# Moving the transposition of x from the Tensor engine to staged copies, block-moving DMAs and Vector 32×32 transposes

A Trainium2 kernel in raw Bass, reviewed for correctness before it was run.

## The reference

~~~python
import jax, jax.numpy as jnp
from jax import lax
import numpy as np
D_MODEL = 2048
BATCH = 1
SEQ = 256
DEPTH = 1
CHUNK = 64
Q_BLOCK = 128
MEM_LEN = 256
EPS = 1e-6
CONV_WIDTH = 1024
SHORT_CONV_K = 3
DIFF_HEADS = 8
DIFF_QK_DIM = 64
DIFF_V_DIM = 2 * DIFF_QK_DIM
DIFF_QK_WIDTH = DIFF_HEADS * 2 * DIFF_QK_DIM
DIFF_WIDTH = DIFF_HEADS * DIFF_V_DIM
CROSS_HEADS = 4
CROSS_HEAD_DIM = 256
CROSS_WIDTH = CROSS_HEADS * CROSS_HEAD_DIM
N_BRANCH = 3
D_FF = 5632
FFN_CONV_K = 3
IN_SPLITS = (CONV_WIDTH, CONV_WIDTH, CONV_WIDTH, DIFF_QK_WIDTH, DIFF_QK_WIDTH, DIFF_WIDTH, CROSS_WIDTH)
IN_WIDTH = sum(IN_SPLITS)
IN_OFFSETS = tuple(int(o) for o in np.cumsum(IN_SPLITS)[:-1])
kernel_name = "hybrid_gated_conv_diffattn_memxattn_block"
def rmsnorm(x, g):
    xf = x.astype(jnp.float32)
    y = xf * lax.rsqrt(jnp.mean(xf * xf, axis=-1, keepdims=True) + EPS)
    return (y * g.astype(jnp.float32)).astype(x.dtype)
def causal_dwconv(u, w):
    k = w.shape[0]
    return lax.conv_general_dilated(
        u, w[:, None, :].astype(u.dtype), window_strides=(1,), padding=[(k - 1, 0)],
        dimension_numbers=("NWC", "WIO", "NWC"), feature_group_count=u.shape[-1])
def short_conv_mixer(b, c, v, conv_w):
    return b * causal_dwconv(c * v, conv_w)
def diff_attention(q, k, v, lq1, lk1, lq2, lk2, g_sub, lambda_init):
    bsz, seq = q.shape[0], q.shape[1]
    n_blocks = seq // Q_BLOCK
    lam = (jnp.exp(jnp.sum(lq1.astype(jnp.float32) * lk1.astype(jnp.float32)))
           - jnp.exp(jnp.sum(lq2.astype(jnp.float32) * lk2.astype(jnp.float32)))
           + lambda_init)
    qh = q.transpose(0, 2, 3, 1, 4)
    kh = k.transpose(0, 2, 3, 1, 4)
    vh = v.transpose(0, 2, 1, 3)
    q_blocks = jnp.moveaxis(
        qh.reshape(bsz, DIFF_HEADS, 2, n_blocks, Q_BLOCK, DIFF_QK_DIM), 3, 0)
    key_chunk = jnp.arange(seq, dtype=jnp.int32) // CHUNK
    scale = DIFF_QK_DIM ** -0.5
    def block(args):
        qb, start = args
        s = jnp.einsum("bhcqd,bhckd->bhcqk", qb, kh,
                       preferred_element_type=jnp.float32) * scale
        q_chunk = (start + jnp.arange(Q_BLOCK, dtype=jnp.int32)) // CHUNK
        mask = key_chunk[None, :] <= q_chunk[:, None]
        p = jax.nn.softmax(jnp.where(mask, s, -jnp.inf), axis=-1)
        a = p[:, :, 0] - lam * p[:, :, 1]
        return jnp.einsum("bhqk,bhkd->bhqd", a.astype(vh.dtype), vh)
    starts = jnp.arange(n_blocks, dtype=jnp.int32) * Q_BLOCK
    o = lax.map(block, (q_blocks, starts))
    o = o.transpose(1, 0, 3, 2, 4).reshape(bsz, seq, DIFF_HEADS, DIFF_V_DIM)
    o = rmsnorm(o, g_sub) * (1.0 - lambda_init)
    return o.reshape(bsz, seq, DIFF_WIDTH)
def memory_cross_attention(q, mem_n, w_kv):
    bsz, seq = q.shape[0], q.shape[1]
    kv = mem_n @ w_kv
    k, v = jnp.split(kv, 2, axis=-1)
    k = k.reshape(bsz, -1, CROSS_HEADS, CROSS_HEAD_DIM)
    v = v.reshape(bsz, -1, CROSS_HEADS, CROSS_HEAD_DIM)
    s = jnp.einsum("bqhd,bkhd->bhqk", q, k, preferred_element_type=jnp.float32) * CROSS_HEAD_DIM ** -0.5
    p = jax.nn.softmax(s, axis=-1)
    o = jnp.einsum("bhqk,bkhd->bqhd", p.astype(v.dtype), v)
    return o.reshape(bsz, seq, CROSS_WIDTH)
def setup_inputs(seed: int = 0) -> dict:
    key = jax.random.key(seed)
    ks = jax.random.split(key, 26)
    def nrm(k, shape, scale):
        return jax.random.normal(k, shape, jnp.float32) * scale
    def gain(k, shape):
        return 1.0 + 0.05 * jax.random.normal(k, shape, jnp.float32)
    L, D = DEPTH, D_MODEL
    return {
        "x": nrm(ks[0], (BATCH, SEQ, D), 1.0),
        "mem": nrm(ks[1], (BATCH, MEM_LEN, D), 1.0),
        "g_mix_pre": gain(ks[2], (L, D)),
        "w_in": nrm(ks[3], (L, D, IN_WIDTH), D ** -0.5),
        "w_gate": nrm(ks[4], (L, D, N_BRANCH * D), D ** -0.5),
        "b_gate": nrm(ks[5], (L, N_BRANCH * D), 0.02),
        "conv_w": nrm(ks[6], (L, SHORT_CONV_K, CONV_WIDTH), SHORT_CONV_K ** -0.5),
        "w_conv_out": nrm(ks[7], (L, CONV_WIDTH, D), CONV_WIDTH ** -0.5),
        "lambda_q1": nrm(ks[8], (L, DIFF_QK_DIM), 0.1),
        "lambda_k1": nrm(ks[9], (L, DIFF_QK_DIM), 0.1),
        "lambda_q2": nrm(ks[10], (L, DIFF_QK_DIM), 0.1),
        "lambda_k2": nrm(ks[11], (L, DIFF_QK_DIM), 0.1),
        "g_diff_sub": gain(ks[12], (L, DIFF_V_DIM)),
        "w_diff_out": nrm(ks[13], (L, DIFF_WIDTH, D), DIFF_WIDTH ** -0.5),
        "g_mem": gain(ks[14], (L, D)),
        "w_mem_kv": nrm(ks[15], (L, D, 2 * CROSS_WIDTH), D ** -0.5),
        "w_cross_out": nrm(ks[16], (L, CROSS_WIDTH, D), CROSS_WIDTH ** -0.5),
        "w_o": nrm(ks[17], (L, D, D), D ** -0.5),
        "g_mix_post": gain(ks[18], (L, D)),
        "g_ffn_pre": gain(ks[19], (L, D)),
        "w_up": nrm(ks[20], (L, D, 2 * D_FF), D ** -0.5),
        "ffn_conv_w": nrm(ks[21], (L, FFN_CONV_K, 2 * D_FF), FFN_CONV_K ** -0.5),
        "w_down": nrm(ks[22], (L, D_FF, D), D_FF ** -0.5),
        "g_ffn_post": gain(ks[23], (L, D)),
    }
def reference(x, mem, g_mix_pre, w_in, w_gate, b_gate, conv_w, w_conv_out,
              lambda_q1, lambda_k1, lambda_q2, lambda_k2, g_diff_sub, w_diff_out,
              g_mem, w_mem_kv, w_cross_out, w_o, g_mix_post,
              g_ffn_pre, w_up, ffn_conv_w, w_down, g_ffn_post):
    bsz, seq = x.shape[0], x.shape[1]
    for l in range(DEPTH):
        lambda_init = 0.8 - 0.6 * float(np.exp(-0.3 * l))
        h = rmsnorm(x, g_mix_pre[l])
        proj = h @ w_in[l]
        cb, cc, cv, dq, dk, dv, xq = jnp.split(proj, IN_OFFSETS, axis=-1)
        y_conv = short_conv_mixer(cb, cc, cv, conv_w[l]) @ w_conv_out[l]
        y_diff = diff_attention(
            dq.reshape(bsz, seq, DIFF_HEADS, 2, DIFF_QK_DIM),
            dk.reshape(bsz, seq, DIFF_HEADS, 2, DIFF_QK_DIM),
            dv.reshape(bsz, seq, DIFF_HEADS, DIFF_V_DIM),
            lambda_q1[l], lambda_k1[l], lambda_q2[l], lambda_k2[l],
            g_diff_sub[l], lambda_init) @ w_diff_out[l]
        y_cross = memory_cross_attention(
            xq.reshape(bsz, seq, CROSS_HEADS, CROSS_HEAD_DIM),
            rmsnorm(mem, g_mem[l]), w_mem_kv[l]) @ w_cross_out[l]
        gates = jax.nn.sigmoid(h @ w_gate[l] + b_gate[l])
        g_a, g_b, g_c = jnp.split(gates, N_BRANCH, axis=-1)
        merged = g_a * y_conv + g_b * y_diff + g_c * y_cross
        x = x + rmsnorm(merged @ w_o[l], g_mix_post[l])
        h = rmsnorm(x, g_ffn_pre[l])
        u = causal_dwconv(h @ w_up[l], ffn_conv_w[l])
        gate, val = jnp.split(u, 2, axis=-1)
        x = x + rmsnorm((jax.nn.silu(gate) * val) @ w_down[l], g_ffn_post[l])
    return x
_drawn_inputs = setup_inputs
def setup_inputs(seed=0):
    import zlib
    import numpy as np
    out = dict(_drawn_inputs(seed))
    spreads = {}
    factors = {'b_gate': 8.0, 'lambda_k1': 8.0, 'lambda_q2': 8.0, 'g_mem': 8.0}
    for name, (base, spread) in spreads.items():
        noise = np.random.default_rng([zlib.crc32(name.encode()), seed]).standard_normal(out[name].shape)
        drawn = base * np.exp(spread * noise) if base else spread * noise
        out[name] = __import__('jax').numpy.asarray(drawn.astype(out[name].dtype))
    for name, factor in factors.items():
        out[name] = (out[name] * factor).astype(out[name].dtype)
    return out
~~~

## The kernel before

This version passed the check below.

Parts that the change does not touch are left out, as marked.

~~~python
from contextlib import ExitStack
import concourse.bass as bass
from concourse import mybir
F32 = mybir.dt.float32
F32R = mybir.dt.float32r
ALU = mybir.AluOpType
ACT = mybir.ActivationFunctionType
AX = mybir.AxisListType
P = 128
NT = 2
TOK = NT * P
CW = 512
BPC = CW // P
KB = 2
RING = 4
EPS = 1e-6
LAMBDA_INIT = 0.8 - 0.6 * 1.0
AHEAD = 1
MID = [(0, 0), (0, 1), (0, 2), (0, 3), (1, 0), (1, 1), (1, 2), (1, 3)]
SQ = 32
WARM = 6
def build_block_kernel(nc, x, mem, g_mix_pre, w_in, w_gate, b_gate, conv_w, w_conv_out,
# ... lines 23 to 25 left out
    D = x.shape[2]
    CONV = conv_w.shape[2]
    FF = w_down.shape[1]
    CROSS = w_cross_out.shape[1]
    DIFF = w_diff_out.shape[1]
    DH, DQK = 8, 64
    CH, CHD = 4, CROSS // 4
    DK = D // P
    HK = CONV // P
    FK = FF // P
    NCH = D // CW
    NUP = FF // CW
    GATE_OF = (0, 2, 1)
    assert x.shape[1] == TOK and mem.shape[1] == TOK and DIFF == DH * P and CONV == DIFF == CROSS
    in_cols = {"cb": 0, "cc": CONV, "cv": 2 * CONV, "dq": 3 * CONV, "dk": 4 * CONV, "dv": 5 * CONV, "xq": 6 * CONV}
    proj = [("mv", 0), ("mv", 1), ("mk", 0), ("mk", 1), ("xq", 0), ("xq", 1),
            ("cc", 0), ("cv", 0), ("cc", 1), ("cv", 1), ("cb", 0), ("cb", 1),
            ("dq", 0), ("dq", 1), ("dk", 0), ("dk", 1), ("dv", 0), ("dv", 1)]
    NP = len(proj)
    turned = [p for p in proj if p[0] in ("mk", "xq", "cv", "cb", "dq", "dk")]
    TI = {p: k for k, p in enumerate(turned)}
    X_PREP = [(1, 7), (2, 7), (3, 7), (4, 5)]
    CROSS_STEP = 7
    T_MERGE = len(turned)
    CONVS = [p for p in turned if p[0] in ("cv", "cb")]
    R_MERGE = len(CONVS)
    MOVED = 16 * (P // SQ) ** 2
    CB = DK // KB
    OB = HK // KB
    DB = FK // KB
    DBV = -(-DB // RING) * RING
    SB = CB + OB
    N_BR = NP * CB
    N_O = N_BR + 3 * NCH * SB
    N_UP = N_O + NCH * CB
    N_DN = N_UP + 2 * NUP * CB
    E_BR = NP // 2
    E_O = E_BR + 3 * NCH
    E_UP = E_O + NCH // 2
    E_DN = E_UP + NUP
    with ExitStack() as ctx:
        def sem(name):
            return ctx.enter_context(nc.semaphore(name))
        K = 1024
        base = -(-nc.sbuf_base // 32) * 32
        CONST, CONST_SIZE = 48 * K, 3 * K + 512
        RA = CONST + CONST_SIZE
        RB = RA + 32 * K
        RD = RB + 32 * K
        RC = RD + 76 * K
        ctx.enter_context(nc.sbuf_tensor("arena", [P, (RC + 16 * K) // 4], F32))
# ... lines 77 to 91 left out
        NV = 2 * DK + 3 * HK + 1
# ... lines 93 to 121 left out
        table_warm = const("table_warm", [P, NT])
        g_pre_v, g_ffn_v = vecs[:, 0:DK], vecs[:, DK:2 * DK]
        taps_v = vecs[:, 2 * DK:2 * DK + 3 * HK]
        hT_hi = at("hT_hi", RA, [P, DK, TOK], F32R)
        hT_lo = at("hT_lo", RA + 16 * K, [P, DK, TOK], F32R)
        h2_hi, h2_lo = hT_hi, hT_lo
        y_down = at("y_down", RA, [P, NT, D])
        g_last = at("g_last", RA + 16 * K, [P, D])
# ... lines 130 to 132 left out
        kT = at("kT", RB + 8 * K, [P, HK, TOK])
        v_tok = at("v_tok", RB + 16 * K, [P, NT, DIFF])
        xqT = at("xqT", RB + 24 * K, [P, HK, TOK])
        mixT_hi = at("mixT_hi", RB, [P, DK, TOK], F32R)
        mixT_lo = at("mixT_lo", RB + 16 * K, [P, DK, TOK], F32R)
        mem_sb = at("mem_sb", RC, [P, NT, D])
        y_conv_hi = at("y_conv_hi", RC, [P, HK, TOK], F32R)
        y_conv_lo = at("y_conv_lo", RC + 8 * K, [P, HK, TOK], F32R)
        x_res = at("x_res", RC, [P, NT, D])
        x_sb = at("x_sb", RD, [P, NT, D])
        y_diff_hi = at("y_diff_hi", RD, [P, HK, TOK], F32R)
        y_diff_lo = at("y_diff_lo", RD + 8 * K, [P, HK, TOK], F32R)
        y_mix = at("y_mix", RD, [P, NT, D])
        mkT = at("mkT", RD + 16 * K, [P, HK, TOK])
        mv_tok = at("mv_tok", RD + 24 * K, [P, NT, CROSS])
        merged = at("merged", RD + 16 * K, [P, NT, D])
        stage = at("stage", RD + 32 * K, [P, NT, CW])
        y_cross_hi = at("y_cross_hi", RD + 36 * K, [P, HK, TOK], F32R)
        y_cross_lo = at("y_cross_lo", RD + 44 * K, [P, HK, TOK], F32R)
        g_post = at("g_post", RD + 36 * K, [P, D])
        merge_stage = at("merge_stage", RD + 32 * K, [P, P // SQ, BPC, NT, SQ])
        merge_moved = at("merge_moved", RD + 68 * K, [P, P // SQ, BPC * NT, SQ])
        merge_turned = at("merge_turned", RD + 72 * K, [P, BPC, TOK])
        proj_stage = at("proj_stage", RD + 32 * K, [P, P // SQ, BPC, NT, SQ])
        proj_moved = at("proj_moved", RD, [P, P // SQ, BPC * NT, SQ])
        proj_turned = at("proj_turned", RD + 8 * K, [P, BPC * NT, P])
        proj_ch = proj_turned.rearrange("p (b t) n -> p b (t n)", t=NT)
        cc_sb = at("cc_sb", RD + 52 * K, [P, NT, CW])
        convT = at("convT", RD + 56 * K, [P, HK, TOK])
        y_tmp = at("y_tmp", RD + 64 * K, [P, BPC, TOK])
        p_cross = at("p_cross", RD + 68 * K, [P, NT, TOK])
        p_crossT = at("p_crossT", RD + 70 * K, [P, NT, TOK])
        gmem_rows = at("gmem_rows", RD + 70 * K, [P, P])
        vec_rows = at("vec_rows", RD + 52 * K, [P, P])
        up_rows = at("up_rows", RD + 53 * K, [P, 3, P])
        lam_rows = at("lam_rows", RD + 55 * K, [P, 4, DQK])
        lam_prod = at("lam_prod", RD + 56 * K, [P, 2, DQK])
        gate_pre = at("gate_pre", RD + 52 * K, [P, NT, CW])
        gate_tanh = at("gate_tanh", RD + 56 * K, [P, NT, CW])
        gated = at("gated", RD + 60 * K, [P, NT, CW])
        bias_bc = at("bias_bc", RD + 64 * K, [P, CW])
# ... lines 174 to 191 left out
        PS = ctx.enter_context(nc.psum_tensor("PS", [P, 8, CW], F32))
        ACC = [PS[:, 0:2, :], PS[:, 2:4, :]]
        MID_T = [PS[:, 4 + p % 4, :].rearrange("p (b t) -> p b t", t=P) for p in range(len(MID))]
        TURN = PS[:, 4:6, :].rearrange("p b (c t) -> p (b c) t", t=TOK)
        SCORE = PS[:, 6:8, :]
        SCORE_T = PS[:, 6:8, :].rearrange("p b (c t) -> p (b c) t", t=TOK)
        mem_in = [sem(f"mem_in{g}") for g in range(NCH)]
        mem_first = sem("mem_first")
        x_in = [sem(f"x_in{g}") for g in range(NCH)]
        gmem_in, vec_in, lam_in, up_rows_in = (sem(n) for n in ("gmem_in", "vec_in", "lam_in", "up_rows_in"))
        bias_in, xres_in, gpost_in, glast_in = (sem(n) for n in ("bias_in", "xres_in", "gpost_in", "glast_in"))
        raw_in = [sem(f"raw_in{s}") for s in range(RING)]
        stream_pace = sem("stream_pace")
        norm_pace, act_pace = sem("norm_pace"), sem("act_pace")
        hi_ready = sem("hi_ready")
        lo_ready = sem("lo_ready")
        block_done = sem("block_done")
        evacuated = [sem("evacuated0"), sem("evacuated1")]
        ident_ready, zero_ready, const_turned, const_ready = (sem(n) for n in ("ident_ready", "zero_ready", "const_turned", "const_ready"))
        first_turned = sem("first_turned")
        first_hi = sem("first_hi")
        prep_turned, prep_hi, prep_lo = (sem(n) for n in ("prep_turned", "prep_hi", "prep_lo"))
        squares = sem("squares")
        rms_ready = sem("rms_ready")
        rms_mean = sem("rms_mean")
        lam_mul, lam_dot, lam_e, lam_ready = (sem(n) for n in ("lam_mul", "lam_dot", "lam_e", "lam_ready"))
        turned_done = sem("turned_done")
        turned_read = sem("turned_read")
        proj_in = sem("proj_in")
        merge_in = sem("merge_in")
        tap0, tap1 = sem("tap0"), sem("tap1")
        yconv_hi, yconv_lo = sem("yconv_hi"), sem("yconv_lo")
        x_scores, x_top, x_exp, x_norm, x_inv = (sem(n) for n in ("x_scores", "x_top", "x_exp", "x_norm", "x_inv"))
        x_pT, x_pT_sb, x_oT, x_hi, x_lo, x_max = (sem(n) for n in ("x_pT", "x_pT_sb", "x_oT", "x_hi", "x_lo", "x_max"))
        d_qk, d_scores, d_mask, d_max, d_top, d_exp = (sem(n) for n in ("d_qk", "d_scores", "d_mask", "d_max", "d_top", "d_exp"))
        d_inv, d_scaled, d_a, d_aT, d_aT_sb, d_o = (sem(n) for n in ("d_inv", "d_scaled", "d_a", "d_aT", "d_aT_sb", "d_o"))
        d_sq, d_ms, d_r, d_on, d_oT, d_hi, d_lo = (sem(n) for n in ("d_sq", "d_ms", "d_r", "d_on", "d_oT", "d_hi", "d_lo"))
        gate_ready, gated_sum, mix_hi = (sem(n) for n in ("gate_ready", "gated_sum", "mix_hi"))
        first_tile, mix_last = sem("first_tile"), sem("mix_last")
        mid_turned, mid_hi, mid_lo = (sem(n) for n in ("mid_turned", "mid_hi", "mid_lo"))
        up_out, up_turned, up_conv = (sem(n) for n in ("up_out", "up_squares", "up_conv"))
        up_in = [sem("up_in_gate"), sem("up_in_value")]
        mix_sq, mix_sum, x_new, h2_sq = (sem(n) for n in ("mix_sq", "mix_sum", "x_new", "h2_sq"))
        silu_done, prod_done, act_hi_done, act_lo_done = (sem(n) for n in ("silu_done", "prod_done", "act_hi_done", "act_lo_done"))
        down_first = sem("down_first")
        down_sq, down_y, down_sum, out_ready, out_stored = (sem(n) for n in ("down_sq", "down_y", "down_sum", "out_ready", "out_stored"))
        block = ctx.enter_context(nc.Block())
        def cols(w, k0, c0):
            return w[0, k0 * P:(k0 + KB) * P, bass.ds(c0, CW)].rearrange("(c p) n -> p c n", p=P)
        def gate_slot(j):
            return gate_conv[:, bass.ds(BPC * j, BPC), :]
# ... lines 243 to 250 left out
            return 4 * N_DN + 16 * (j * per_chunk + i // RING + 1)
        @block.sync
        def _(sp):
            def load(n, i, w, k0, c0):
                if not isinstance(n, int) or n + i >= RING:
                    sp.wait_ge(lo_ready, n + i - RING + 1)
                    if not isinstance(n, int):
                        sp.sem_inc(stream_pace, 1)
                sp.dma_start(raw[i % RING][:], cols(w, k0, c0)).then_inc(raw_in[i % RING], 16)
            def mem_columns(c0, c1, landed):
                sp.dma_start(mem_sb[:, :, c0:c1], mem[0, :, c0:c1].rearrange("(t p) n -> p t n", p=P)).then_inc(landed, 16)
            def constants():
                for dst, src in ((vec_rows[0:DK, :], g_mix_pre[0].rearrange("(b p) -> b p", p=P)),
                                 (vec_rows[DK:2 * DK, :], g_ffn_pre[0].rearrange("(b p) -> b p", p=P)),
                                 (vec_rows[2 * DK:2 * DK + 3 * HK, :], conv_w[0].rearrange("k (b p) -> (k b) p", p=P)),
                                 (vec_rows[2 * DK + 3 * HK:NV, :], g_diff_sub)):
                    sp.dma_start(dst, src).then_inc(vec_in, 16)
                sp.dma_start(up_rows[0:2 * FK, :, :], ffn_conv_w[0].rearrange("k (b p) -> b k p", p=P)).then_inc(up_rows_in, 16)
                for n, l in enumerate((lambda_q1, lambda_k1, lambda_q2, lambda_k2)):
                    sp.dma_start(lam_rows[:, n, :], l[0].partition_broadcast(P)).then_inc(lam_in, 16)
            def move_squares_proj(c, a):
                k = TI[proj[c]]
                if a == 0:
                    sp.wait_ge(evacuated[c % 2], c // 2 + 1)
                    if k:
                        sp.wait_ge(turned_done, k)
                    else:
                        sp.wait_ge(prep_lo, 2 * (NCH + 2))
                        sp.wait_ge(squares, 4)
                for m in range(P // SQ):
                    sp.dma_start(proj_moved[SQ * m:SQ * (m + 1), a, :, :].rearrange("p q n -> p (q n)"),
                                 proj_stage[SQ * a:SQ * (a + 1), m, :, :, :].rearrange("p b t n -> p (b t n)")).then_inc(proj_in, 16)
            for c, (name, half) in enumerate(proj):
                for i in range(CB):
                    if c == 0 and i == 0:
                        mem_columns(0, KB * P, mem_first)
                    elif c == 0 and i < NCH:
                        mem_columns(i * CW, (i + 1) * CW, mem_in[i])
                    if name == "mk":
                        load(c * CB, i, w_mem_kv, i * KB, half * CW)
                    elif name == "mv":
                        load(c * CB, i, w_mem_kv, i * KB, CROSS + half * CW)
                    else:
                        load(c * CB, i, w_in, i * KB, in_cols[name] + half * CW)
                    if c == 0 and i == 0:
                        mem_columns(KB * P, CW, mem_in[0])
                    if c >= 2 and proj[c - 2] in TI and i < P // SQ:
                        move_squares_proj(c - 2, i)
                    if c == 0 and i == NCH - 1:
                        constants()
                    if c == 0 and i >= NCH:
                        g = i - NCH
                        sp.dma_start(x_sb[:, :, g * CW:(g + 1) * CW],
                                     x[0, :, g * CW:(g + 1) * CW].rearrange("(t p) n -> p t n", p=P)).then_inc(x_in[g], 16)
            def move_merged(j, a):
                if a == 0:
                    sp.wait_ge(gated_sum, NCH + j + 1)
                    sp.sem_inc(stream_pace, 1)
                    sp.wait_ge(turned_done, T_MERGE + j)
                    sp.sem_inc(stream_pace, 1)
                for m in range(P // SQ):
                    sp.dma_start(merge_moved[SQ * m:SQ * (m + 1), a, :, :].rearrange("p q n -> p (q n)"),
                                 merge_stage[SQ * a:SQ * (a + 1), m, :, :, :].rearrange("p b t n -> p (b t n)")).then_inc(merge_in, 16)
            def branch_step(r, j):
                q = NCH * r + j
                n = N_BR + SB * q
                for i in range(CB):
                    load(n, i, w_gate, i * KB, GATE_OF[r] * D + j * CW)
                    if r == 1 and isinstance(j, int) and i in (5, 7):
                        t = (5, 7).index(i)
                        sp.wait_ge(block_done, N_BR + SB * NCH)
                        sp.dma_start(x_res[:, t, :], x[0, t * P:(t + 1) * P, :]).then_inc(xres_in, 16)
# ... lines 323 to 426 left out
        def _(act):
# ... lines 428 to 432 left out
            def split(n, i, landed=None, inc=1):
                act.wait_ge(raw_in[i % RING], 4 * n + 16 * (i // RING + 1) if landed is None else landed)
                if not isinstance(n, int) or n + i >= RING:
                    act.wait_ge(block_done, n + i - RING + 1)
                nc.scalar.activation(w_hi[i % RING][:], raw[i % RING][:], ACT.Copy).then_inc(hi_ready, inc)
            def prepare(G, g, src, gains, dst, blocks=range(BPC)):
                if blocks[0] == 0 and G == 0:
                    act.wait_ge(first_turned, 1)
                else:
                    act.wait_ge(prep_turned, G + 1)
                for b in blocks:
                    last = nc.scalar.activation(dst[:, BPC * g + b, :], src[:, b, :], ACT.Copy,
                                                scale=gains[:, BPC * g + b:BPC * g + b + 1])
                    if b % KB == KB - 1:
# ... lines 447 to 451 left out
            def evacuate(c, n_end, dst, scale):
                act.wait_ge(block_done, n_end)
                for t in range(NT):
                    last = nc.scalar.activation(dst[:, t, :], ACC[c % 2][:, t, :], ACT.Copy, scale=scale[:, t:t + 1])
                last.then_inc(evacuated[c % 2], 1)
            def after_projection(c):
# ... lines 458 to 472 left out
                elif name != "cv":
                    if TI[proj[c]]:
                        act.wait_ge(proj_in, MOVED * TI[proj[c]])
                    scale = r_mem if name == "mk" else r_x
                    act.wait_ge(block_done, n_end)
                    for t in range(NT):
                        last = nc.scalar.activation(proj_stage[:, :, :, t, :], ACC[c % 2][:, t, :].rearrange("p (b m n) -> p m b n", b=BPC, n=SQ),
                                                    ACT.Copy, scale=scale[:, t:t + 1])
                    last.then_inc(evacuated[c % 2], 1)
            def first_tap(k, dst, taps):
                act.wait_ge(turned_done, k + 1)
                for b in range(BPC):
                    last = nc.scalar.activation(dst[:, b, :], proj_ch[:, b, :], ACT.Copy, scale=taps[b])
                last.then_inc(tap0, 1)
            def cross_exp(h):
                act.wait_ge(x_top, h + 1)
                for t in range(NT):
                    last = nc.scalar.activation(p_cross[:, t, :], PS[:, 6, t * TOK:(t + 1) * TOK], ACT.Exp,
                                                bias=neg_top[:, 0, t:t + 1], scale=CHD ** -0.5,
                                                accum_out=psum_e[:, 0, t:t + 1])
                last.then_inc(x_exp, 1)
            act.wait_ge(const_ready, 1)
            prepare(0, 0, TURN, gmem_v, memT_hi, range(KB))
            for c, (name, half) in enumerate(proj):
                for i in range(CB):
                    if c == 0 and i == 1:
                        prepare(0, 0, TURN, gmem_v, memT_hi, range(KB, BPC))
                    if c or i:
                        split(c * CB, i)
                    if i == 3 and c:
                        after_projection(c - 1)
                    if c == 0 and i in (1, 3, 5):
                        g = (i + 1) // 2
                        prepare(g, g, (TURN, SCORE_T)[g % 2], gmem_v, memT_hi)
                    if c == 0 and i >= 6:
                        row_squares(i - 6, mem_sb, sq_mem, i - 6)
                    if (c, i) in X_PREP:
                        g = X_PREP.index((c, i))
                        if g == 0:
                            act.wait_ge(const_ready, 3)
                        prepare(NCH + g, g, SCORE_T, g_pre_v, hT_hi)
                    if c == 1 and i in (4, 5):
                        if i == 4:
                            for g in range(NCH):
                                act.wait_ge(x_in[g], 16)
                        row_squares(i - 2, x_sb, sq_x, i - 4)
                    if c == 1 and i == 6:
                        act.wait_ge(lam_dot, 1)
                        nc.scalar.activation(lam_exp[:], lam_dots[:], ACT.Exp).then_inc(lam_e, 1)
                    if i == 3 and c >= 2 and proj[c - 2][0] == "cv":
                        hp = proj[c - 2][1]
                        first_tap(TI[proj[c - 2]], convT[:, BPC * hp:BPC * (hp + 1), :],
                                  [taps_v[:, 2 * HK + BPC * hp + b:2 * HK + BPC * hp + b + 1] for b in range(BPC)])
                    if i == 4 and c >= 2 and proj[c - 2][0] == "cb":
                        hp = proj[c - 2][1]
                        act.wait_ge(turned_read, CONVS.index(proj[c - 2]) + 1)
                        nc.scalar.activation(y_conv_hi[:, BPC * hp:BPC * (hp + 1), :], y_tmp[:], ACT.Copy).then_inc(yconv_hi, 1)
                    h = c - CROSS_STEP
                    if 0 <= h < CH:
                        if i == 4:
                            cross_exp(h)
                        if i == 7:
                            act.wait_ge(x_pT, h + 1)
                            nc.scalar.activation(p_crossT[:], PS[:, 7, :].rearrange("p (a b) -> p a b", a=NT), ACT.Copy).then_inc(x_pT_sb, 1)
                        if i == 7:
                            act.wait_ge(x_oT, h + 1)
                            nc.scalar.activation(y_cross_hi[:, 2 * h:2 * h + 2, :],
                                                 PS[:, 6, :].rearrange("p (a b) -> p a b", a=2), ACT.Copy).then_inc(x_hi, 1)
            def merge_hi(j, src):
                act.wait_ge(turned_done, T_MERGE + j + 1)
                nc.scalar.activation(mixT_hi[:, bass.ds(BPC * j, BPC), :], src, ACT.Copy, scale=0.5).then_inc(mix_hi, 1)
            def branch_step(r, j, jp):
                q = NCH * r + j
                n = N_BR + SB * q
                for i in range(SB):
# ... lines 548 to 552 left out
                    if r < 2:
# ... lines 554 to 561 left out
                        if i == 7:
                            act.wait_ge(d_aT, q + 1)
                            nc.scalar.activation(a_diffT[:], PS[:, 4, 0:3 * P], ACT.Copy).then_inc(d_aT_sb, 1)
                        if i == 8:
                            act.wait_ge(d_o, q + 1)
# ... lines 567 to 570 left out
                        if i == 11:
                            act.wait_ge(d_oT, q + 1)
                            nc.scalar.activation(y_diff_hi[:, bass.ds(q, 1), :], PS[:, 4, 0:TOK].rearrange("p (a t) -> p a t", a=1), ACT.Copy,
                                                 scale=g_sub[:, 0:1]).then_inc(d_hi, 1)
                    if i == 11:
# ... lines 576 to 589 left out
            def split_kept(n, i, fresh=False):
                act.wait_ge(raw_in[i % RING], 4 * n + 16 * (i // RING + 1))
                if not (fresh and i < RING):
                    act.wait_ge(block_done, n + i - 2 * RING + 1)
                nc.scalar.activation(kept_hi[i][:], raw[i % RING][:], ACT.Copy).then_inc(hi_ready, 1)
            for c in range(NCH):
                for i in range(CB):
# ... lines 597 to 615 left out
            def middle_hi(p):
                t, g = MID[p]
                act.wait_ge(mid_turned, p + 1)
                for b in range(BPC):
                    k = BPC * g + b
                    last = nc.scalar.activation(h2_hi[:, k, t * P:(t + 1) * P], MID_T[p][:, b, :], ACT.Copy, scale=g_ffn_v[:, k:k + 1])
                last.then_inc(mid_hi, 1)
            def middle():
# ... lines 624 to 641 left out
            def up_evacuate(j, half):
# ... lines 643 to 647 left out
                for t in range(NT):
                    last = nc.scalar.activation(up_stage[half][:, :, :, t, :], ACC[half][:, t, :].rearrange("p (b m n) -> p m b n", b=BPC, n=SQ),
                                                ACT.Copy, scale=r_h2[:, t:t + 1])
                last.then_inc(up_out, 1)
            def up_first_tap(j, half, dst):
# ... lines 653 to 655 left out
                for b in range(BPC):
                    last = nc.scalar.activation(dst(j, b), turned_ch[:, b, :], ACT.Copy,
                                                scale=up_taps[:, 2, bass.ds(half * FK + BPC * j + b, 1)])
                last.then_inc(tap0, 1)
# ... lines 660 to 669 left out
            def value_done(j, i):
                if i == 3:
                    up_first_tap(j, 1, value_block)
                if i == 7:
                    act.wait_ge(prod_done, AHEAD + j + 1)
                    if not isinstance(j, int):
                        act.sem_inc(act_pace, 1)
                    nc.scalar.activation(act_hi[:, bass.ds(BPC * j, BPC), :], value_slot(j), ACT.Copy).then_inc(act_hi_done, 1)
            def up_step(j, jp):
                n = N_UP + 2 * CB * j
# ... lines 680 to 721 left out
        def _(dve):
            def split(n, i, inc=1):
                dve.wait_ge(hi_ready, n + i + 1)
                nc.vector.tensor_tensor(w_lo[i % RING][:], raw[i % RING][:], w_hi[i % RING][:].bitcast(F32),
                                        ALU.subtract).then_inc(lo_ready, inc)
            def prepare(G, g, src, gains, hi, lo, blocks=range(BPC)):
                for b in blocks:
                    kb = BPC * g + b
# ... lines 730 to 733 left out
                    if b % KB == KB - 1:
                        last.then_inc(prep_lo, 1)
            dve.sem_inc(prod_done, AHEAD)
            dve.sem_inc(act_lo_done, AHEAD)
# ... lines 738 to 743 left out
            dve.wait_ge(const_ready, 1)
            prepare(0, 0, TURN, gmem_v, memT_hi, memT_lo, range(KB))
            prepare(0, 0, TURN, gmem_v, memT_hi, memT_lo, range(KB, BPC))
            def constants():
                dve.wait_ge(const_turned, 2)
# ... lines 749 to 767 left out
            def conv_count(k):
                return [TI[("cv", 0)], TI[("cv", 1)]].index(k)
            def evacuate_conv(c):
                dve.wait_ge(proj_in, MOVED * TI[proj[c]])
                dve.wait_ge(evacuated[(c - 1) % 2], (c - 1) // 2 + 1)
                dve.wait_ge(block_done, (c + 1) * CB)
# ... lines 774 to 780 left out
            def turn_squares(c):
                name, half = proj[c]
                k = TI[proj[c]]
                dve.wait_ge(proj_in, MOVED * (k + 1))
                if name in ("cv", "cb"):
                    if CONVS.index(proj[c]):
                        dve.wait_ge(turned_read, CONVS.index(proj[c]))
                    dst = proj_turned
                else:
# ... lines 790 to 794 left out
            def after_projection(c, i):
# ... lines 796 to 801 left out
                if i == 2 and name == "cb":
                    dve.wait_ge(turned_done, TI[proj[c]] + 1)
                    dve.wait_ge(turned_read, CONVS.index(("cv", 1)) + 1)
                    nc.vector.tensor_tensor(y_tmp[:], proj_ch[:], convT[:, s, :], ALU.mult).then_inc(turned_read, 1)
                if i == 4 and name == "cb":
                    dve.wait_ge(yconv_hi, half + 1)
                    nc.vector.tensor_tensor(y_conv_lo[:, s, :], y_tmp[:], y_conv_hi[:, s, :].bitcast(F32),
                                            ALU.subtract).then_inc(yconv_lo, 1)
            for c, (name, half) in enumerate(proj):
                for i in range(CB):
                    if c or i:
                        split(c * CB, i)
                    if i == 3 and c and proj[c - 1][0] == "cv":
                        evacuate_conv(c - 1)
                    if c >= 2 and proj[c - 2] in TI:
                        after_projection(c - 2, i)
                    if c == 0 and i in (1, 3, 5):
                        g = (i + 1) // 2
                        prepare(g, g, (TURN, SCORE_T)[g % 2], gmem_v, memT_hi, memT_lo)
                    if c == 1 and i == 0:
                        constants()
                    if (c, i) in X_PREP:
                        g = X_PREP.index((c, i))
                        prepare(NCH + g, g, SCORE_T, g_pre_v, hT_hi, hT_lo)
                    if c == 2 and i == 0:
                        dve.wait_ge(lam_e, 1)
                        nc.vector.scalar_tensor_tensor(out=minus_lam[:], in0=lam_exp[:, 1:2], scalar=LAMBDA_INIT, in1=lam_exp[:, 0:1],
                                                       op0=ALU.subtract, op1=ALU.subtract).then_inc(lam_ready, 1)
                    h = c - CROSS_STEP
                    if 0 <= h < CH:
                        if i == 3:
                            dve.wait_ge(x_scores, h + 1)
                            if h:
                                dve.wait_ge(x_exp, h)
                            nc.vector.tensor_reduce(top[:, 0, :], PS[:, 6, :].rearrange("p (t k) -> p t k", t=NT), AX.X,
                                                    ALU.max).then_inc(x_max, 1)
                            dve.wait_ge(x_max, h + 1)
                            nc.vector.tensor_scalar(neg_top[:, 0, :], top[:, 0, :], -CHD ** -0.5, None, ALU.mult).then_inc(x_top, 1)
                        if i == 5:
                            dve.wait_ge(x_exp, h + 1)
                            nc.vector.reciprocal(inv_e[:, 0, :], psum_e[:, 0, :]).then_inc(x_inv, 1)
                            dve.wait_ge(x_inv, h + 1)
                            for t in range(NT):
                                last = nc.vector.tensor_scalar(p_cross[:, t, :], p_cross[:, t, :], inv_e[:, 0, t:t + 1], None, ALU.mult)
# ... lines 846 to 880 left out
            def branch_step(r, j, rp, jp):
                q = NCH * r + j
                n = N_BR + SB * q
                for i in range(SB):
# ... lines 885 to 887 left out
                    if i == 9 and rp == 2:
                        dve.wait_ge(merge_in, MOVED * (jp + 1))
                        for a in range(P // SQ):
                            last = nc.vector.transpose(merge_turned.rearrange("p b (t n) -> p (b t) n", t=NT)[:, :, SQ * a:SQ * (a + 1)], merge_moved[:, a, :, :])
# ... lines 892 to 1108 left out
        def _(pe):
# ... lines 1110 to 1122 left out
            def warm(count):
                for _ in range(count):
                    nc.tensor.matmul(PS[:, 3, 0:P], ident[:], ident[:], start=True, stop=True)
            def turn(src, dst, signal, blocks=range(BPC)):
                for t in range(NT):
                    for b in blocks:
# ... lines 1129 to 1134 left out
            def turn_memory(g):
                if g >= 2:
                    pe.wait_ge(prep_lo, 2 * (g - 1))
                pe.wait_ge(mem_in[g], 16)
                turn(mem_sb[:, :, g * CW:(g + 1) * CW], (TURN, SCORE_T)[g % 2], prep_turned)
            def turn_constants():
                pe.wait_ge(vec_in, 64)
# ... lines 1142 to 1146 left out
            pe.wait_ge(mem_first, 16)
            turn(mem_sb[:, :, 0:CW], TURN, first_turned, range(KB))
            pe.wait_ge(mem_in[0], 16)
            turn(mem_sb[:, :, 0:CW], TURN, prep_turned, range(KB, BPC))
            warm(WARM)
            pe.wait_ge(const_ready, 1)
            for c, (name, half) in enumerate(proj):
                acc = ACC[c % 2]
                if c >= 2:
                    pe.wait_ge(evacuated[c % 2], c // 2)
                elif c == 1:
                    pe.wait_ge(const_ready, 3)
                on_mem = name in ("mk", "mv")
                for i in range(CB):
                    if c == 0 or c == NCH:
                        pe.wait_ge(prep_lo, (0 if c == 0 else 2 * NCH) + i + 1)
                    multiply(c * CB, i, CB, memT_hi if on_mem else hT_hi, memT_lo if on_mem else hT_lo, lambda t: acc[:, t, :])
                    if c == 0 and i in (0, 1, 3):
                        turn_memory((0, 1, 3).index(i) + 1)
                    if c == 0 and i == CB - 1:
                        turn_constants()
                    if (c, i + 4) in X_PREP:
                        g = X_PREP.index((c, i + 4))
                        pe.wait_ge(x_in[g], 16)
                        pe.wait_ge(prep_lo, 2 * (NCH + g))
                        turn(x_sb[:, :, g * CW:(g + 1) * CW], SCORE_T, prep_turned)
                    h = c - CROSS_STEP
                    if 0 <= h < CH:
                        if i == 0:
                            if h:
                                pe.wait_ge(x_lo, h)
                            pe.wait_ge(turned_done, TI[("xq", h // 2)] + 1)
                            for t in range(NT):
                                for kk in range(2):
                                    last = nc.tensor.matmul(PS[:, 6, t * TOK:(t + 1) * TOK], xqT[:, 2 * h + kk, t * P:(t + 1) * P],
                                                            mkT[:, 2 * h + kk, :], start=kk == 0, stop=kk == 1)
                            last.then_inc(x_scores, 1)
                        if i == 3:
                            pe.wait_ge(x_norm, h + 1)
                            for kb in range(NT):
                                for t in range(NT):
                                    last = nc.tensor.transpose(PS[:, 7, kb * TOK + t * P:kb * TOK + (t + 1) * P],
                                                               p_cross[:, t, kb * P:(kb + 1) * P], ident[:])
                            last.then_inc(x_pT, 1)
                        if i == 4:
                            pe.wait_ge(x_pT_sb, h + 1)
# ... lines 1193 to 1198 left out
            def turn_merged(k):
                pe.wait_ge(gated_sum, k - T_MERGE + NCH + 1)
                if not (isinstance(k, int) and k == T_MERGE):
                    pe.wait_ge(turned_read, R_MERGE + k - T_MERGE)
                turn(stage, TURN, turned_done)
            def branch_step(r, j, jp):
                q = NCH * r + j
                n = N_BR + SB * q
                pe.wait_ge(evacuated[0], E_BR + q)
                for i in range(SB):
                    if i < CB:
                        multiply(n, i, CB, hT_hi, hT_lo, lambda t: ACC[0][:, t, :])
                    else:
                        if i == CB:
# ... lines 1213 to 1291 left out
            def first_gate():
                def ready(t, i):
                    pe.wait_ge(mid_lo, NCH * t + i // 2 + 1)
                def after(t, i):
                    if (t, i) in ((0, 5), (0, 7), (1, 0), (1, 1)):
                        middle_turn(4 + ((0, 5), (0, 7), (1, 0), (1, 1)).index((t, i)))
                pe.wait_ge(evacuated[0], E_UP)
                by_tile(N_UP, h2_hi, h2_lo, ACC[0], ready, after)
# ... lines 1300 to 1353 left out
_INS = ['x', 'mem', 'g_mix_pre', 'w_in', 'w_gate', 'b_gate', 'conv_w', 'w_conv_out', 'lambda_q1', 'lambda_k1',
        'lambda_q2', 'lambda_k2', 'g_diff_sub', 'w_diff_out', 'g_mem', 'w_mem_kv', 'w_cross_out', 'w_o',
        'g_mix_post', 'g_ffn_pre', 'w_up', 'ffn_conv_w', 'w_down', 'g_ffn_post']
def kernel(**inputs):
# ... lines 1358 to 1363 left out
    for name in _INS:
        a = _np.ascontiguousarray(inputs[name])
        arrays[f"in_{name}_dram"] = a
        args.append(nc.dram_tensor(f"in_{name}_dram", a.shape, _mybir.dt.from_np(a.dtype), kind="ExternalInput").ap())
    out = nc.dram_tensor("out_0_dram", inputs["x"].shape, _mybir.dt.float32, kind="ExternalOutput").ap()
# ... lines 1369 to 1372 left out
~~~

## The change

The change takes the transposition of x off the Tensor engine and out of the PSUM score banks. ACT copies each 512-column group of x into a block-ordered staging tile, the SP queue moves its 32×32 blocks across partitions, and DVE transposes them into `x_turned`, as the projection path already does. Staging and moved tiles are double-buffered over the four groups in arena space that is idle this early. The hi/lo preparation then reads `x_turned`, and the schedule is keyed to `X_COPY` steps.

~~~diff
--- before.py
+++ after.py
@@ -43,9 +43,9 @@
             ("dq", 0), ("dq", 1), ("dk", 0), ("dk", 1), ("dv", 0), ("dv", 1)]
     NP = len(proj)
     turned = [p for p in proj if p[0] in ("mk", "xq", "cv", "cb", "dq", "dk")]
     TI = {p: k for k, p in enumerate(turned)}
-    X_PREP = [(1, 7), (2, 7), (3, 7), (4, 5)]
+    X_COPY = [6, 11, 16, 21]
     CROSS_STEP = 7
     T_MERGE = len(turned)
     CONVS = [p for p in turned if p[0] in ("cv", "cb")]
     R_MERGE = len(CONVS)
@@ -149,8 +149,11 @@
         stage = at("stage", RD + 32 * K, [P, NT, CW])
         y_cross_hi = at("y_cross_hi", RD + 36 * K, [P, HK, TOK], F32R)
         y_cross_lo = at("y_cross_lo", RD + 44 * K, [P, HK, TOK], F32R)
         g_post = at("g_post", RD + 36 * K, [P, D])
+        x_stage = [at("x_stage0", RD + 36 * K, [P, P // SQ, BPC, NT, SQ]), at("x_stage1", RD + 68 * K, [P, P // SQ, BPC, NT, SQ])]
+        x_moved = [at(f"x_moved{h}", RD + (40 + 4 * h) * K, [P, P // SQ, BPC * NT, SQ]) for h in range(2)]
+        x_turned = at("x_turned", RD + 48 * K, [P, BPC, TOK])
         merge_stage = at("merge_stage", RD + 32 * K, [P, P // SQ, BPC, NT, SQ])
         merge_moved = at("merge_moved", RD + 68 * K, [P, P // SQ, BPC * NT, SQ])
         merge_turned = at("merge_turned", RD + 72 * K, [P, BPC, TOK])
         proj_stage = at("proj_stage", RD + 32 * K, [P, P // SQ, BPC, NT, SQ])
@@ -218,8 +221,9 @@
         turned_done = sem("turned_done")
         turned_read = sem("turned_read")
         proj_in = sem("proj_in")
         merge_in = sem("merge_in")
+        x_copied, x_moved_in = sem("x_copied"), sem("x_moved_in")
         tap0, tap1 = sem("tap0"), sem("tap1")
         yconv_hi, yconv_lo = sem("yconv_hi"), sem("yconv_lo")
         x_scores, x_top, x_exp, x_norm, x_inv = (sem(n) for n in ("x_scores", "x_top", "x_exp", "x_norm", "x_inv"))
         x_pT, x_pT_sb, x_oT, x_hi, x_lo, x_max = (sem(n) for n in ("x_pT", "x_pT_sb", "x_oT", "x_hi", "x_lo", "x_max"))
@@ -267,16 +271,24 @@
                     sp.dma_start(dst, src).then_inc(vec_in, 16)
                 sp.dma_start(up_rows[0:2 * FK, :, :], ffn_conv_w[0].rearrange("k (b p) -> b k p", p=P)).then_inc(up_rows_in, 16)
                 for n, l in enumerate((lambda_q1, lambda_k1, lambda_q2, lambda_k2)):
                     sp.dma_start(lam_rows[:, n, :], l[0].partition_broadcast(P)).then_inc(lam_in, 16)
+            def move_x(g, a):
+                if a == 0:
+                    sp.wait_ge(x_copied, g + 1)
+                    if g >= 2:
+                        sp.wait_ge(prep_turned, NCH + g - 1)
+                for m in range(P // SQ):
+                    sp.dma_start(x_moved[g % 2][SQ * m:SQ * (m + 1), a, :, :].rearrange("p q n -> p (q n)"),
+                                 x_stage[g % 2][SQ * a:SQ * (a + 1), m, :, :, :].rearrange("p b t n -> p (b t n)")).then_inc(x_moved_in, 16)
             def move_squares_proj(c, a):
                 k = TI[proj[c]]
                 if a == 0:
                     sp.wait_ge(evacuated[c % 2], c // 2 + 1)
                     if k:
                         sp.wait_ge(turned_done, k)
                     else:
-                        sp.wait_ge(prep_lo, 2 * (NCH + 2))
+                        sp.wait_ge(x_copied, NCH)
                         sp.wait_ge(squares, 4)
                 for m in range(P // SQ):
                     sp.dma_start(proj_moved[SQ * m:SQ * (m + 1), a, :, :].rearrange("p q n -> p (q n)"),
                                  proj_stage[SQ * a:SQ * (a + 1), m, :, :, :].rearrange("p b t n -> p (b t n)")).then_inc(proj_in, 16)
@@ -293,8 +305,11 @@
                     else:
                         load(c * CB, i, w_in, i * KB, in_cols[name] + half * CW)
                     if c == 0 and i == 0:
                         mem_columns(KB * P, CW, mem_in[0])
+                    for g in range(NCH):
+                        if 0 <= c * CB + i - X_COPY[g] - 5 < P // SQ:
+                            move_x(g, c * CB + i - X_COPY[g] - 5)
                     if c >= 2 and proj[c - 2] in TI and i < P // SQ:
                         move_squares_proj(c - 2, i)
                     if c == 0 and i == NCH - 1:
                         constants()
@@ -505,13 +520,22 @@
                         g = (i + 1) // 2
                         prepare(g, g, (TURN, SCORE_T)[g % 2], gmem_v, memT_hi)
                     if c == 0 and i >= 6:
                         row_squares(i - 6, mem_sb, sq_mem, i - 6)
-                    if (c, i) in X_PREP:
-                        g = X_PREP.index((c, i))
+                    if c * CB + i in X_COPY:
+                        g = X_COPY.index(c * CB + i)
+                        act.wait_ge(x_in[g], 16)
+                        if g >= 2:
+                            act.wait_ge(x_moved_in, MOVED * (g - 1))
+                        for t in range(NT):
+                            last = nc.scalar.activation(x_stage[g % 2][:, :, :, t, :],
+                                                        x_sb[:, t, g * CW:(g + 1) * CW].rearrange("p (b m n) -> p m b n", b=BPC, n=SQ), ACT.Copy)
+                        last.then_inc(x_copied, 1)
+                    if c * CB + i - 7 in X_COPY:
+                        g = X_COPY.index(c * CB + i - 7)
                         if g == 0:
                             act.wait_ge(const_ready, 3)
-                        prepare(NCH + g, g, SCORE_T, g_pre_v, hT_hi)
+                        prepare(NCH + g, g, x_turned, g_pre_v, hT_hi)
                     if c == 1 and i in (4, 5):
                         if i == 4:
                             for g in range(NCH):
                                 act.wait_ge(x_in[g], 16)
@@ -819,11 +843,17 @@
                         g = (i + 1) // 2
                         prepare(g, g, (TURN, SCORE_T)[g % 2], gmem_v, memT_hi, memT_lo)
                     if c == 1 and i == 0:
                         constants()
-                    if (c, i) in X_PREP:
-                        g = X_PREP.index((c, i))
-                        prepare(NCH + g, g, SCORE_T, g_pre_v, hT_hi, hT_lo)
+                    if c * CB + i - 6 in X_COPY:
+                        g = X_COPY.index(c * CB + i - 6)
+                        dve.wait_ge(x_moved_in, MOVED * (g + 1))
+                        for a in range(P // SQ):
+                            last = nc.vector.transpose(x_turned.rearrange("p b (t n) -> p (b t) n", t=NT)[:, :, SQ * a:SQ * (a + 1)], x_moved[g % 2][:, a, :, :])
+                        last.then_inc(prep_turned, 1)
+                    if c * CB + i - 8 in X_COPY:
+                        g = X_COPY.index(c * CB + i - 8)
+                        prepare(NCH + g, g, x_turned, g_pre_v, hT_hi, hT_lo)
                     if c == 2 and i == 0:
                         dve.wait_ge(lam_e, 1)
                         nc.vector.scalar_tensor_tensor(out=minus_lam[:], in0=lam_exp[:, 1:2], scalar=LAMBDA_INIT, in1=lam_exp[:, 0:1],
                                                        op0=ALU.subtract, op1=ALU.subtract).then_inc(lam_ready, 1)
@@ -1164,13 +1194,8 @@
                     if c == 0 and i in (0, 1, 3):
                         turn_memory((0, 1, 3).index(i) + 1)
                     if c == 0 and i == CB - 1:
                         turn_constants()
-                    if (c, i + 4) in X_PREP:
-                        g = X_PREP.index((c, i + 4))
-                        pe.wait_ge(x_in[g], 16)
-                        pe.wait_ge(prep_lo, 2 * (NCH + g))
-                        turn(x_sb[:, :, g * CW:(g + 1) * CW], SCORE_T, prep_turned)
                     h = c - CROSS_STEP
                     if 0 <= h < CH:
                         if i == 0:
                             if h:
~~~

## The check

The check is the build for the chip, then a run in the instruction-level simulator with its race detector on. The run must end, and the outputs must be finite and agree with the reference within bounds. The ways it can end:

A. it passes
B. a data race: two accesses to the same memory (SBUF, PSUM or DRAM) that nothing orders, a PSUM bank conflict among them
C. a semaphore race: a wait that different increments can meet, or an increment or clear that is not ordered with a wait and can change what the wait sees
D. deadlock or hang: instructions wait on each other for ever, whether the build finds the cycle, the simulator stops, or the run times out
E. NaN or inf turns up in an output or on the way
F. wrong values: finite, but they differ from the reference by more than the check allows
G. a read of memory that was never written or still holds another tile's data, or an access out of bounds
H. the build refuses the kernel: no space, an operand or instruction that the hardware rules do not allow, or a check of the builder such as low-precision accumulation
I. the chip stops the program with an error

## The review, before the run

Steps are numbered s = c*CB + i, with CB = 8 and NCH = 4.

**Layout.** `x_stage` holds [m, b, t, n]. The DMA puts rows 32a+r of block m at partitions 32m+r, index a. The 32×32 transpose then puts feature 32m+n on partitions and token 128t+32a+r in the free dimension. That is what `prepare` expects as `src[:, b, :]`, and it matches the `proj_stage` path. Safe.

**Space.** `x_stage0`, both `x_moved` tiles and `x_turned` fill RD+36K to RD+52K, later `y_cross_hi/lo`. `x_stage1` is RD+68K to RD+72K, over `gmem_rows`, `p_cross` and `p_crossT`. Among visible tensors, `gmem_rows` is consumed before `const_ready` 1, which ACT awaits first. The others are written from c = 7. The scratch output of `row_squares` is not visible and leaves a small doubt. It matters more now that `hT_hi` is first written at step 13 rather than 15.

**`x_sb` reuse.** `proj_moved` overwrites `x_sb`. SP now waits `x_copied` 4 and `squares` 4, which covers both ACT readers. Safe.

**`x_turned` reuse.** ACT reads at X+7 and DVE at X+8, after `prep_hi`. The next transpose is at X+11. It waits for moves that SP ends at X+13, behind `lo_ready` X+10, which DVE gives after those reads, so it is safe if that wait holds.

**`prep_turned`.** PE supplies 1 to 4 and DVE supplies 5 to 8. ACT's wait for 4, then `prep_hi` into DVE, orders PE's last increment before DVE's first. Safe.

**Deadlock.** DVE step 12 needs SP step 14, whose load needs `lo_ready` 11, which is split 10. SP step 21 needs `prep_turned` 5, from DVE step 12. ACT step 13 needs DVE step 12. PE waits for `prep_lo` up to 16 only in c = 4, and DVE finishes that at step 29. No cycle.

**`x_moved_in`, the least trusted place.** Each group adds 16 DMAs × 16 = 256 = MOVED to one semaphore shared by all four groups. DVE waits `x_moved_in, MOVED * (g + 1)`. For 256 to mean that group 0 has landed, no DMA of group 1 may be issued before DVE has passed that wait, unless SP is already ordered after the completion of all of group 0's DMAs.

- SP issues group 0 at steps 11 to 14 and group 1 at steps 16 to 19.
- `move_x(1, 0)` waits only `x_copied` 2. The guard `if g >= 2` skips group 1.
- The load at SP step 16 waits `lo_ready` ≥ 16-4+1 = 13, which is DVE's split 12.
- DVE's wait for 256 is in step 12 but after that split. Only SP step 17, which needs `lo_ready` 14, is ordered behind it.

So the four a = 0 DMAs of group 1, up to 64 increments, can be in flight with the tail of group 0. The count of 256 can be met with part of group 0 missing, while DVE reads `x_moved[0]`.

The same gap recurs:

- Group 2's first moves at SP step 21 need `lo_ready` 18 and `prep_turned` 5, which is group 0 turned. Group 1's wait for 512 follows split 17.
- Group 3's first moves at SP step 26 need `lo_ready` 23 and `prep_turned` 6. Group 2's wait for 768 follows split 22.

The `NCH + g - 1` guard protects the two-slot `x_moved` buffer but not the single counter.

The Trainium skill's "DMA: Bandwidth & Descriptors" page says that completion is not FIFO per issuing engine, and that two in-flight DMAs sharing a semaphore can fill each other's count. It asks for one semaphore per in-flight slot. The older path avoids this: `move_squares_proj` waits `turned_done, k`, so the previous group has been consumed before new increments can start. Two semaphores indexed by g % 2, or waiting for group g-1's turn, would close the gap.

Timing probably lets group 0 land first, so values would likely be right. A race detector that works from ordering should still object to the wait. It might report the same gap as a data race on `x_moved`.

Chances: A 0.19, B 0.11, C 0.59, D 0.03, E 0.01, F 0.04, G 0.01, H 0.01, I 0.01.

Forecast: C.

## The result

The version failed with a semaphore race.

~~~text
SemaphoreRace: DVE (I-3942) waits for semaphore $150 x_moved_in >= 256, which can be met by SP (I-217) (incremented it to 80), SP (I-218) (incremented it to 96), SP (I-219) (incremented it to 112), SP (I-220) (incremented it to 128), SP (I-223) (incremented it to 144), SP (I-224) (incremented it to 160), SP (I-225) (incremented it to 176), SP (I-226) (incremented it to 192), SP (I-229) (incremented it to 208), SP (I-230) (incremented it to 224), SP (I-231) (incremented it to 240), SP (I-232) (incremented it to 256) and also by SP (I-219) (incremented it to 112), SP (I-220) (incremented it to 128), SP (I-223) (incremented it to 144), SP (I-224) (incremented it to 160), SP (I-225) (incremented it to 176), SP (I-226) (incremented it to 192), SP (I-229) (incremented it to 208), SP (I-230) (incremented it to 224), SP (I-231) (incremented it to 240), SP (I-232) (incremented it to 256), SP (I-238) (incremented it to 272), SP (I-239) (incremented it to 288): on hardware the wait may pass after either.
~~~

## The repair

A later version passed the same check. Against the failing version:

~~~diff
--- before.py
+++ after.py
@@ -216,19 +216,20 @@
         prep_turned, prep_hi, prep_lo = (sem(n) for n in ("prep_turned", "prep_hi", "prep_lo"))
         squares = sem("squares")
         rms_ready = sem("rms_ready")
         rms_mean = sem("rms_mean")
         lam_mul, lam_dot, lam_e, lam_ready = (sem(n) for n in ("lam_mul", "lam_dot", "lam_e", "lam_ready"))
         turned_done = sem("turned_done")
         turned_read = sem("turned_read")
         proj_in = sem("proj_in")
         merge_in = sem("merge_in")
-        x_copied, x_moved_in = sem("x_copied"), sem("x_moved_in")
+        x_copied = sem("x_copied")
+        x_moved_in = [sem("x_moved_in0"), sem("x_moved_in1")]
         tap0, tap1 = sem("tap0"), sem("tap1")
         yconv_hi, yconv_lo = sem("yconv_hi"), sem("yconv_lo")
         x_scores, x_top, x_exp, x_norm, x_inv = (sem(n) for n in ("x_scores", "x_top", "x_exp", "x_norm", "x_inv"))
         x_pT, x_pT_sb, x_oT, x_hi, x_lo, x_max = (sem(n) for n in ("x_pT", "x_pT_sb", "x_oT", "x_hi", "x_lo", "x_max"))
         d_qk, d_scores, d_mask, d_max, d_top, d_exp = (sem(n) for n in ("d_qk", "d_scores", "d_mask", "d_max", "d_top", "d_exp"))
         d_inv, d_scaled, d_a, d_aT, d_aT_sb, d_o = (sem(n) for n in ("d_inv", "d_scaled", "d_a", "d_aT", "d_aT_sb", "d_o"))
         d_sq, d_ms, d_r, d_on, d_oT, d_hi, d_lo = (sem(n) for n in ("d_sq", "d_ms", "d_r", "d_on", "d_oT", "d_hi", "d_lo"))
         gate_ready, gated_sum, mix_hi = (sem(n) for n in ("gate_ready", "gated_sum", "mix_hi"))
         first_tile, mix_last = sem("first_tile"), sem("mix_last")
@@ -273,19 +274,19 @@
                 for n, l in enumerate((lambda_q1, lambda_k1, lambda_q2, lambda_k2)):
                     sp.dma_start(lam_rows[:, n, :], l[0].partition_broadcast(P)).then_inc(lam_in, 16)
             def move_x(g, a):
                 if a == 0:
                     sp.wait_ge(x_copied, g + 1)
                     if g >= 2:
                         sp.wait_ge(prep_turned, NCH + g - 1)
                 for m in range(P // SQ):
                     sp.dma_start(x_moved[g % 2][SQ * m:SQ * (m + 1), a, :, :].rearrange("p q n -> p (q n)"),
-                                 x_stage[g % 2][SQ * a:SQ * (a + 1), m, :, :, :].rearrange("p b t n -> p (b t n)")).then_inc(x_moved_in, 16)
+                                 x_stage[g % 2][SQ * a:SQ * (a + 1), m, :, :, :].rearrange("p b t n -> p (b t n)")).then_inc(x_moved_in[g % 2], 16)
             def move_squares_proj(c, a):
                 k = TI[proj[c]]
                 if a == 0:
                     sp.wait_ge(evacuated[c % 2], c // 2 + 1)
                     if k:
                         sp.wait_ge(turned_done, k)
                     else:
                         sp.wait_ge(x_copied, NCH)
                         sp.wait_ge(squares, 4)
@@ -519,19 +520,19 @@
                     if c == 0 and i in (1, 3, 5):
                         g = (i + 1) // 2
                         prepare(g, g, (TURN, SCORE_T)[g % 2], gmem_v, memT_hi)
                     if c == 0 and i >= 6:
                         row_squares(i - 6, mem_sb, sq_mem, i - 6)
                     if c * CB + i in X_COPY:
                         g = X_COPY.index(c * CB + i)
                         act.wait_ge(x_in[g], 16)
                         if g >= 2:
-                            act.wait_ge(x_moved_in, MOVED * (g - 1))
+                            act.wait_ge(x_moved_in[g % 2], MOVED * (g // 2))
                         for t in range(NT):
                             last = nc.scalar.activation(x_stage[g % 2][:, :, :, t, :],
                                                         x_sb[:, t, g * CW:(g + 1) * CW].rearrange("p (b m n) -> p m b n", b=BPC, n=SQ), ACT.Copy)
                         last.then_inc(x_copied, 1)
                     if c * CB + i - 7 in X_COPY:
                         g = X_COPY.index(c * CB + i - 7)
                         if g == 0:
                             act.wait_ge(const_ready, 3)
                         prepare(NCH + g, g, x_turned, g_pre_v, hT_hi)
@@ -840,19 +841,19 @@
                     if c >= 2 and proj[c - 2] in TI:
                         after_projection(c - 2, i)
                     if c == 0 and i in (1, 3, 5):
                         g = (i + 1) // 2
                         prepare(g, g, (TURN, SCORE_T)[g % 2], gmem_v, memT_hi, memT_lo)
                     if c == 1 and i == 0:
                         constants()
                     if c * CB + i - 6 in X_COPY:
                         g = X_COPY.index(c * CB + i - 6)
-                        dve.wait_ge(x_moved_in, MOVED * (g + 1))
+                        dve.wait_ge(x_moved_in[g % 2], MOVED * (g // 2 + 1))
                         for a in range(P // SQ):
                             last = nc.vector.transpose(x_turned.rearrange("p b (t n) -> p (b t) n", t=NT)[:, :, SQ * a:SQ * (a + 1)], x_moved[g % 2][:, a, :, :])
                         last.then_inc(prep_turned, 1)
                     if c * CB + i - 8 in X_COPY:
                         g = X_COPY.index(c * CB + i - 8)
                         prepare(NCH + g, g, x_turned, g_pre_v, hT_hi, hT_lo)
                     if c == 2 and i == 0:
                         dve.wait_ge(lam_e, 1)
                         nc.vector.scalar_tensor_tensor(out=minus_lam[:], in0=lam_exp[:, 1:2], scalar=LAMBDA_INIT, in1=lam_exp[:, 0:1],
~~~

## Why

Every block move of every group increments one semaphore. The line is `...rearrange("p b t n -> p (b t n)")).then_inc(x_moved_in, 16)`. A group is four calls of `move_x` with four DMAs each, so 16 × 16 = 256 = `MOVED`. DVE then waits `dve.wait_ge(x_moved_in, MOVED * (g + 1))`. For group 0 that is 256, the value in the message.

The value proves that group 0 has landed only if no move of group 1 can start before the wait passes, unless SP already knows that all of group 0 has landed. With s = c·CB + i and `X_COPY = [6, 11, 16, 21]`:

- SP issues group 0 at s = 11 to 14 and the first four moves of group 1 at s = 16.
- `move_x(1, 0)` waits for `x_copied` 2, which ACT gives at s = 11. The guard `if g >= 2:` leaves group 1 without a `prep_turned` wait.
- The load before it at s = 16 waits for `lo_ready` 13, from DVE's split 12. DVE's wait for 256 comes after that split, in the same step.
- The first load that lies behind the wait is the one at s = 17 (`lo_ready` 14, split 13).

So up to four moves of group 1 may be in flight while DVE waits.

The message shows this. In its first set the last increment is I-232 "to 256", the sixteenth move. I-238 and I-239, "to 272" and "to 288", are the seventeenth and eighteenth, so the first two of group 1. The second set leaves out I-217 and I-218, the fifth and sixth moves (group 0, a = 1, m = 0 and 1), and uses I-238 and I-239 in their place. Both sets hold twelve moves, 192. The first four moves, 64, are in neither list, and 64 + 192 = 256.

The same gap lies before later waits on this counter. Group 2's first moves (s = 21) are not ordered behind DVE's wait for 512, nor group 3's (s = 26) behind its wait for 768. ACT's `act.wait_ge(x_moved_in, MOVED * (g - 1))`, which guards the overwrite of `x_stage`, waits on the same counter. The message names only DVE's wait for 256.

The repair makes `x_moved_in` a list of two semaphores and indexes it by `g % 2` in the increment and in both waits. Groups 0 and 2 share one, groups 1 and 3 the other. On the first, DVE and ACT wait for 256. Group 2's increments cannot come before either wait has passed:

- its moves wait for `prep_turned` 5, which DVE gives after its wait and its transposes of group 0;
- they also wait for `x_copied` 3, which ACT gives after its own wait and copy.

Groups 1 and 3 go the same way with `prep_turned` 6 and `x_copied` 4. The last waits, `MOVED * (g // 2 + 1)` = 512, need all 32 moves of their semaphore. This cures the fault: the wait now proves that the right buffer is full. The guard `if g >= 2:` stays as it was, and its distance of two groups now matches the two semaphores.

Every changed line belongs to the cure; the separate `x_copied` declaration only follows from the split. The evidence does not settle why the message lists two of the four possible moves of group 1, nor why the first four of group 0 are absent. Whether DVE read stale bytes in any run is not shown.

## On a chip

It could do harm: DVE could transpose parts of `x_moved[0]` that have not landed and give wrong values with no error. The Trainium skill's page "DMA: Bandwidth & Descriptors" says that DMAs need not complete in issue order and reports stale reads on trn2 when two in-flight DMAs shared a semaphore. Whether group 0 would still be in flight when group 1 starts in this kernel was not run.

## The review in hindsight

The forecast was right, and so was the cause. The deciding step compared positions inside one DVE step: the load at SP step 16 "waits `lo_ready` ≥ 16-4+1 = 13, which is DVE's split 12", and "DVE's wait for 256 is in step 12 but after that split". That left exactly four moves of group 1 unordered, and the message's I-238 and I-239 are two of them. Separating the guard on the buffer from the guard on the counter also held: the `NCH + g - 1` wait keeps `x_moved` safe from being overwritten but does not keep group g's increments out of group g-1's count. One of the two remedies it named is the repair.

There is one omission. On this counter the review followed only DVE's waits. ACT's `act.wait_ge(x_moved_in, MOVED * (g - 1))` relies on the same counter before it overwrites `x_stage`, and the repair had to change it too. The doubt about the scratch output of `row_squares` played no part in the failure.

## What to carry to other kernels

When a transfer gains a second buffer, check the completion semaphore as well as the buffer: if both groups increment one semaphore, a reuse guard that lets two groups be in flight also lets the later group's increments fill the earlier group's count. For each cumulative wait on a DMA semaphore, find the first later DMA that increments it and show that this DMA is issued only after the wait has passed, or only after its issuer is ordered behind the completion of all the DMAs that the wait counts. The position of a wait within its step counts, since a signal given earlier in the same step proves nothing about it. One semaphore per slot, with the next use of the slot held behind the consumer, passed the check here.
